# Projection-unit schedule of the selection phase: two half passes over the weight chunks, a reload gap between them, and evacuation moved later in the step pipeline

A Trainium2 kernel in raw Bass, reviewed for correctness before it was run.

## The reference

~~~python
import jax, jax.numpy as jnp
from jax import lax
import numpy as np
D_MODEL = 1024
BATCH = 1
SEQ = 2048
DEPTH = 1
CHUNK = 64
N_META = 16
HEAD_DIM = 64
A_HEADS = 8
A_KV_HEADS = 2
A_WINDOW = 128
A_WINDOW_CHUNKS = A_WINDOW // CHUNK
B_HEADS = 8
B_KV_RANK = 128
IDX_HEADS = 8
IDX_DIM = 64
TOPK_MAX = 256
B_Q_BLOCK = 64
D_FF = -(-8 * D_MODEL // (3 * 256)) * 256
DEEPNORM_ALPHA = (2 * DEPTH) ** 0.25
DEEPNORM_BETA = (8 * DEPTH) ** -0.25
A_Q = A_HEADS * HEAD_DIM
A_KV = A_KV_HEADS * HEAD_DIM
B_Q = B_HEADS * HEAD_DIM
IN_COLS = (A_Q, A_KV, A_KV, B_Q, B_KV_RANK, IDX_HEADS * IDX_DIM, IDX_DIM, IDX_HEADS, 2 * D_MODEL)
IN_WIDTH = sum(IN_COLS)
kernel_name = "hybrid_swa_sink_dsa_gated_deepnorm"
def layer_norm(x, g, b, eps=1e-5):
    xf = x.astype(jnp.float32)
    mu = jnp.mean(xf, axis=-1, keepdims=True)
    xc = xf - mu
    var = jnp.mean(xc * xc, axis=-1, keepdims=True)
    return (xc * lax.rsqrt(var + eps) * g.astype(jnp.float32) + b.astype(jnp.float32)).astype(x.dtype)
def rms_norm(x, g, eps=1e-6):
    xf = x.astype(jnp.float32)
    ms = jnp.mean(xf * xf, axis=-1, keepdims=True)
    return (xf * lax.rsqrt(ms + eps) * g.astype(jnp.float32)).astype(x.dtype)
def alibi_slopes(n):
    return 2.0 ** (-8.0 * jnp.arange(1, n + 1, dtype=jnp.float32) / n)
def chunk_index(pos):
    return jnp.where(pos < N_META, 0, 1 + (pos - N_META) // CHUNK)
def softmax_with_sink(logits, sink):
    sink_col = jnp.broadcast_to(sink, logits.shape[:-1] + (1,))
    p = jax.nn.softmax(jnp.concatenate([logits, sink_col], axis=-1), axis=-1)
    return p[..., :-1]
def swa_sink_attention(q, k, v, sinks):
    B, L, _ = q.shape
    S = L - N_META
    NC = S // CHUNK
    G = A_HEADS // A_KV_HEADS
    WC = A_WINDOW_CHUNKS * CHUNK
    q = q.reshape(B, L, A_KV_HEADS, G, HEAD_DIM) * (HEAD_DIM ** -0.5)
    k = k.reshape(B, L, A_KV_HEADS, HEAD_DIM)
    v = v.reshape(B, L, A_KV_HEADS, HEAD_DIM)
    slopes = alibi_slopes(A_HEADS).reshape(A_KV_HEADS, G)
    sink = sinks.astype(jnp.float32).reshape(A_KV_HEADS, G)[:, :, None, None]
    qm, km, vm = q[:, :N_META], k[:, :N_META], v[:, :N_META]
    pm = jnp.arange(N_META)
    dist_mm = jnp.abs(pm[:, None] - pm[None, :]).astype(jnp.float32)
    s_mm = jnp.einsum('bqkgd,bskd->bkgqs', qm, km).astype(jnp.float32) - slopes[:, :, None, None] * dist_mm
    p_mm = softmax_with_sink(s_mm, sink).astype(v.dtype)
    o_m = jnp.einsum('bkgqs,bskd->bqkgd', p_mm, vm).reshape(B, N_META, A_Q)
    qr = q[:, N_META:].reshape(B, NC, CHUNK, A_KV_HEADS, G, HEAD_DIM)
    kr = k[:, N_META:].reshape(B, NC, CHUNK, A_KV_HEADS, HEAD_DIM)
    vr = v[:, N_META:].reshape(B, NC, CHUNK, A_KV_HEADS, HEAD_DIM)
    def band(t):
        pad = ((0, 0), (A_WINDOW_CHUNKS - 1, 0), (0, 0), (0, 0), (0, 0))
        tp = jnp.pad(t, pad)
        parts = [tp[:, A_WINDOW_CHUNKS - 1 - w: A_WINDOW_CHUNKS - 1 - w + NC] for w in range(A_WINDOW_CHUNKS - 1, -1, -1)]
        return jnp.concatenate(parts, axis=2)
    kb, vb = band(kr), band(vr)
    c_ids = jnp.arange(NC)
    q_off = jnp.arange(CHUNK)
    j_off = jnp.arange(WC)
    m_ids = jnp.arange(N_META)
    dist_meta = (N_META + c_ids[:, None, None] * CHUNK + q_off[None, :, None] - m_ids[None, None, :]).astype(jnp.float32)
    dist_band = jnp.abs((A_WINDOW_CHUNKS - 1) * CHUNK + q_off[:, None] - j_off[None, :]).astype(jnp.float32)
    band_valid = (c_ids[:, None] - (A_WINDOW_CHUNKS - 1) + j_off[None, :] // CHUNK) >= 0
    s_meta = jnp.einsum('bcqkgd,bmkd->bckgqm', qr, km).astype(jnp.float32)
    s_meta = s_meta - slopes[None, :, :, None, None] * dist_meta[:, None, None]
    s_band = jnp.einsum('bcqkgd,bcskd->bckgqs', qr, kb).astype(jnp.float32)
    s_band = s_band - slopes[:, :, None, None] * dist_band
    s_band = jnp.where(band_valid[:, None, None, None, :], s_band, -jnp.inf)
    p = softmax_with_sink(jnp.concatenate([s_meta, s_band], axis=-1), sink).astype(v.dtype)
    o_r = (jnp.einsum('bckgqm,bmkd->bcqkgd', p[..., :N_META], vm)
           + jnp.einsum('bckgqs,bcskd->bcqkgd', p[..., N_META:], vb)).reshape(B, S, A_Q)
    return jnp.concatenate([o_m, o_r], axis=1)
def dsa_mla_attention(q, c_kv, q_idx, k_idx, w_idx, w_uk, w_uv, topk):
    B, L, _ = q.shape
    n_blk = -(-L // B_Q_BLOCK)
    L_pad = n_blk * B_Q_BLOCK
    q_pos = jnp.arange(L_pad)
    q_chunk = chunk_index(q_pos)
    k_chunk = chunk_index(jnp.arange(L))
    slopes = alibi_slopes(B_HEADS)
    k_idx32 = k_idx.astype(jnp.float32)
    def to_blocks(t):
        t = jnp.pad(t, [(0, 0), (0, L_pad - L)] + [(0, 0)] * (t.ndim - 2))
        return jnp.moveaxis(t.reshape((B, n_blk, B_Q_BLOCK) + t.shape[2:]), 1, 0)
    xs = (to_blocks(q.reshape(B, L, B_HEADS, HEAD_DIM)),
          to_blocks(q_idx.reshape(B, L, IDX_HEADS, IDX_DIM)),
          to_blocks(w_idx),
          q_pos.reshape(n_blk, B_Q_BLOCK),
          q_chunk.reshape(n_blk, B_Q_BLOCK))
    def block(args):
        qb, qib, wb, tpos, tchunk = args
        visible = k_chunk[None, :] <= tchunk[:, None]
        rel = jax.nn.relu(jnp.einsum('bqhd,bsd->bqhs', qib.astype(jnp.float32), k_idx32))
        score = jnp.einsum('bqh,bqhs->bqs', wb.astype(jnp.float32), rel)
        score = jnp.where(visible[None], score, -jnp.inf)
        top_val, top_idx = lax.top_k(score, topk)
        valid = top_val > -jnp.inf
        c_sel = jax.vmap(lambda c, i: c[i])(c_kv, top_idx)
        q_lat = jnp.einsum('bqhd,hrd->bqhr', qb, w_uk)
        logits = jnp.einsum('bqhr,bqkr->bhqk', q_lat, c_sel).astype(jnp.float32) * (HEAD_DIM ** -0.5)
        dist = jnp.abs(tpos[None, :, None] - top_idx).astype(jnp.float32)
        logits = logits - slopes[None, :, None, None] * dist[:, None]
        logits = jnp.where(valid[:, None], logits, -jnp.inf)
        p = jax.nn.softmax(logits, axis=-1).astype(c_sel.dtype)
        ctx = jnp.einsum('bhqk,bqkr->bqhr', p, c_sel)
        o = jnp.einsum('bqhr,hrd->bqhd', ctx, w_uv)
        return o.reshape(B, B_Q_BLOCK, B_Q)
    out = lax.map(block, xs)
    return jnp.moveaxis(out, 0, 1).reshape(B, L_pad, B_Q)[:, :L]
def hybrid_layer(h, w_in, b_gate, kv_norm_g, w_uk, w_uv, k_idx_g, k_idx_b, sinks, w_o_a, w_o_b, w_out,
                 ln1_g, ln1_b, w_ff_gate, w_ff_up, w_ff_down, ln2_g, ln2_b, topk):
    proj = h @ w_in
    split_points = np.cumsum(IN_COLS)[:-1].tolist()
    qa, ka, va, qb, cb, qi, ki, wi, gates = jnp.split(proj, split_points, axis=-1)
    y_a = swa_sink_attention(qa, ka, va, sinks) @ w_o_a
    c_kv = rms_norm(cb, kv_norm_g)
    k_idx = layer_norm(ki, k_idx_g, k_idx_b)
    w_idx = wi * (IDX_HEADS ** -0.5 * IDX_DIM ** -0.5)
    y_b = dsa_mla_attention(qb, c_kv, qi, k_idx, w_idx, w_uk, w_uv, topk) @ w_o_b
    g = jax.nn.sigmoid(gates + b_gate)
    g_a, g_b = g[..., :D_MODEL], g[..., D_MODEL:]
    mix = (g_a * y_a + g_b * y_b) @ w_out
    h = layer_norm(DEEPNORM_ALPHA * h + mix, ln1_g, ln1_b)
    ff = (jax.nn.silu(h @ w_ff_gate) * (h @ w_ff_up)) @ w_ff_down
    return layer_norm(DEEPNORM_ALPHA * h + ff, ln2_g, ln2_b)
def setup_inputs(seed: int = 0) -> dict:
    key = jax.random.key(seed)
    ks = jax.random.split(key, 24)
    def nrm(k, shape, scale):
        return jax.random.normal(k, shape, jnp.float32) * scale
    beta = DEEPNORM_BETA
    return {
        "x": nrm(ks[0], (BATCH, SEQ, D_MODEL), 1.0),
        "meta_tokens": nrm(ks[1], (N_META, D_MODEL), 1.0),
        "ln0_g": 1.0 + nrm(ks[2], (D_MODEL,), 0.02),
        "ln0_b": nrm(ks[3], (D_MODEL,), 0.02),
        "w_in": nrm(ks[4], (DEPTH, D_MODEL, IN_WIDTH), D_MODEL ** -0.5),
        "b_gate": nrm(ks[5], (DEPTH, 2 * D_MODEL), 0.02),
        "kv_norm_g": 1.0 + nrm(ks[6], (DEPTH, B_KV_RANK), 0.02),
        "w_uk": nrm(ks[7], (DEPTH, B_HEADS, B_KV_RANK, HEAD_DIM), B_KV_RANK ** -0.5),
        "w_uv": nrm(ks[8], (DEPTH, B_HEADS, B_KV_RANK, HEAD_DIM), B_KV_RANK ** -0.5),
        "k_idx_g": 1.0 + nrm(ks[9], (DEPTH, IDX_DIM), 0.02),
        "k_idx_b": nrm(ks[10], (DEPTH, IDX_DIM), 0.02),
        "sinks": nrm(ks[11], (DEPTH, A_HEADS), 0.5),
        "w_o_a": nrm(ks[12], (DEPTH, A_Q, D_MODEL), A_Q ** -0.5 * beta),
        "w_o_b": nrm(ks[13], (DEPTH, B_Q, D_MODEL), B_Q ** -0.5 * beta),
        "w_out": nrm(ks[14], (DEPTH, D_MODEL, D_MODEL), D_MODEL ** -0.5 * beta),
        "ln1_g": 1.0 + nrm(ks[15], (DEPTH, D_MODEL), 0.02),
        "ln1_b": nrm(ks[16], (DEPTH, D_MODEL), 0.02),
        "w_ff_gate": nrm(ks[17], (DEPTH, D_MODEL, D_FF), D_MODEL ** -0.5),
        "w_ff_up": nrm(ks[18], (DEPTH, D_MODEL, D_FF), D_MODEL ** -0.5),
        "w_ff_down": nrm(ks[19], (DEPTH, D_FF, D_MODEL), D_FF ** -0.5 * beta),
        "ln2_g": 1.0 + nrm(ks[20], (DEPTH, D_MODEL), 0.02),
        "ln2_b": nrm(ks[21], (DEPTH, D_MODEL), 0.02),
    }
def reference(x, meta_tokens, ln0_g, ln0_b, w_in, b_gate, kv_norm_g, w_uk, w_uv, k_idx_g, k_idx_b, sinks,
              w_o_a, w_o_b, w_out, ln1_g, ln1_b, w_ff_gate, w_ff_up, w_ff_down, ln2_g, ln2_b):
    B, S, D = x.shape
    topk = min(TOPK_MAX, S // 4)
    meta = jnp.broadcast_to(meta_tokens[None].astype(x.dtype), (B, N_META, D))
    h = layer_norm(jnp.concatenate([meta, x], axis=1), ln0_g, ln0_b)
    for l in range(DEPTH):
        h = hybrid_layer(h, w_in[l], b_gate[l], kv_norm_g[l], w_uk[l], w_uv[l], k_idx_g[l], k_idx_b[l], sinks[l],
                         w_o_a[l], w_o_b[l], w_out[l], ln1_g[l], ln1_b[l], w_ff_gate[l], w_ff_up[l], w_ff_down[l],
                         ln2_g[l], ln2_b[l], topk)
    return h[:, N_META:]
_drawn_inputs = setup_inputs
def setup_inputs(seed=0):
    import zlib
    import numpy as np
    out = dict(_drawn_inputs(seed))
    spreads = {}
    factors = {'meta_tokens': 8.0,
     'b_gate': 8.0,
     'kv_norm_g': 8.0,
     'k_idx_g': 5.134,
     'k_idx_b': 6.364,
     'sinks': 8.0,
     'ln1_g': 2.748,
     'ln1_b': 2.729,
     'ln2_g': 2.953,
     'ln2_b': 2.749}
    for name, (base, spread) in spreads.items():
        noise = np.random.default_rng([zlib.crc32(name.encode()), seed]).standard_normal(out[name].shape)
        drawn = base * np.exp(spread * noise) if base else spread * noise
        out[name] = __import__('jax').numpy.asarray(drawn.astype(out[name].dtype))
    for name, factor in factors.items():
        out[name] = (out[name] * factor).astype(out[name].dtype)
    return out
~~~

## The kernel before

This version passed the check below.

Parts that the change does not touch are left out, as marked.

~~~python
from contextlib import ExitStack
import concourse.bass as bass
from concourse import mybir
ALU = mybir.AluOpType
ACT = mybir.ActivationFunctionType
AX = mybir.AxisListType.X
F32 = mybir.dt.float32
F32R = mybir.dt.float32r
I32 = mybir.dt.int32
BF16 = mybir.dt.bfloat16
P = 128
D = 1024
KT = D // P
SEQ = 2048
META = 16
L = SEQ + META
CHUNK = 64
HEADS = 8
DH = 64
TOPK = 256
DFF = 2816
FT = DFF // P
GROUP = 512
NG = SEQ // GROUP
TPG = GROUP // P
ALPHA = 2.0 ** 0.25
PAD = CHUNK
LP = L + PAD
BIG = 1e37
START = 1
MARK = -3e38
R_QA, R_KA, R_VA, R_QB, R_CB, R_QI, R_KI, R_WI, R_GATE = 0, 512, 640, 768, 1280, 1408, 1920, 1984, 2048
SPLIT_CHUNKS = 16
GATE_COL = 1992
FIRST_CHUNKS, KEY_CHUNKS = [4, 5, 10, 15, 11, 12, 13, 14], 4
WIN = 2 * CHUNK + CHUNK
WA = META + WIN
TINY, TOP = 2.0 ** -126, 3e38
MANTISSA = 23
EXPONENTS = [64, 32, 16, 8, 4, 2, 1]
ROUNDS = len(EXPONENTS) + 1 + MANTISSA
TILES = SEQ // P
STEPS = TILES * HEADS
WH = WA // 2
PT = 4
IDX_AHEAD = 4 * HEADS
FIRST_STEP, LAST_STEP = -IDX_AHEAD - 5, STEPS - HEADS - 1
SINGLES = 5
WIDEST, RELS = 976, 3
def f32(ap):
    return ap.bitcast(F32)
class Scope(ExitStack):
    def __init__(self, nc, tag):
        super().__init__()
        self.nc, self.tag, self.all_sems = nc, tag, []
    def sb(self, name, shape, dt=F32):
        return self.enter_context(self.nc.sbuf_tensor(f"{self.tag}_{name}", shape, dt))
    def ps(self, name, shape):
        return self.enter_context(self.nc.psum_tensor(f"{self.tag}_{name}", shape, F32))
    def sem(self, name):
        self.all_sems.append(self.enter_context(self.nc.semaphore(f"{self.tag}_{name}")))
        return self.all_sems[-1]
    def begin(self, sp):
        for sem in self.all_sems:
            sp.sem_inc(sem, START)
    def sems(self, name, n=2):
        return [self.sem(f"{name}{i}") for i in range(n)]
def matmul3(pe, out, lhs_hi, lhs_lo, rhs_hi, rhs_lo, start, stop):
    pe.matmul(out, lhs_lo, rhs_hi, start=start, stop=False)
    pe.matmul(out, lhs_hi, rhs_hi, start=False, stop=False)
    return pe.matmul(out, lhs_hi, rhs_lo, start=False, stop=stop)
def make_identity(nc, pool, ident, ready):
    pool.memset(ident[:, :], 0.0)
    pool.drain()
    pool.affine_select(out=ident[:, :], in_=ident[:, :], compare_op=ALU.not_equal, fill=1.0, base=0,
                       pattern=[[-1, P]], channel_multiplier=1).then_inc(ready, 1)
def width(t):
    return META + P * (t + 1)
def blocks(t):
    many = -(-width(t) // 1024)
    size = -(-width(t) // many // META) * META
    return [(a, min(size, width(t) - a)) for a in range(0, width(t), size)]
def unit_order():
    paired, single = OTHERS[:-SINGLES], OTHERS[-SINGLES:]
    order = [(c, g) for c in paired for g in (2, 3)] + [(c, 2) for c in single] + [(c, 3) for c in single]
    order += [(c, 0) for c in OTHERS[:SINGLES]] + [(c, 1) for c in OTHERS[:SINGLES]] + [(c, g) for c in OTHERS[SINGLES:] for g in (0, 1)]
    loads, units = [], []
    for i, (c, g) in enumerate(order):
        if i == 0 or order[i - 1][0] != c:
            loads.append(c)
        units.append((c, g, len(loads) - 1))
    return units, loads
def unit_steps():
    def columns(n):
        m, (t, h), (q, at) = n + IDX_AHEAD, divmod(n, HEADS), divmod(n + HEADS, 2 * HEADS)
        index = width(m // HEADS) + 200 if 0 <= m < STEPS else 0
        tally = 2 * width(2 * q + 2) + 600 if q >= 0 and 2 * q + 2 < TILES else 0
        chosen = [1, 2, 1, 2, 1, 1, 1, 0][h] * width(t + 1) if 0 < t < TILES - 1 else 0
        return 200 + 1.2 * index + tally + chosen
    steps, lead, passed, total = {}, -FIRST_STEP - IDX_AHEAD, 0, sum(columns(n) for n in range(-IDX_AHEAD, LAST_STEP + 1))
    done = 0
    for n in range(FIRST_STEP, LAST_STEP + 1):
        passed += columns(n) if n >= -IDX_AHEAD else 0
        due = n - FIRST_STEP + 1 if n < -IDX_AHEAD else lead + (len(UNITS) - lead) * passed / total + 0.01
        m = n + IDX_AHEAD + 3
        if m >= 0 and m % HEADS == 0 and m < STEPS:
            due = max(due, m // HEADS + 3)
        many = min(int(due), len(UNITS)) - done
        steps[n] = list(range(done, done + many))
        done += many
    return steps
OTHERS = [0, 1, 2, 3, 6, 7, 8, 9] + list(range(SPLIT_CHUNKS, 2 * SPLIT_CHUNKS))
UNITS, LOADS = unit_order()
FIRST_OF_LOAD = {k: min(u for u, x in enumerate(UNITS) if x[2] == k) for k in range(len(LOADS))}
LAST_OF_LOAD = {k: max(u for u, x in enumerate(UNITS) if x[2] == k) for k in range(len(LOADS))}
LAST_OF_GROUP = {g: max(u for u, x in enumerate(UNITS) if x[1] == g) for g in range(NG)}
UNIT_STEPS = unit_steps()
def units_in(n):
    return UNIT_STEPS.get(n, [])
def project_and_select(nc, x, meta_tokens, ln0_g, ln0_b, w_in, b_gate, kv_norm_g, k_idx_g, k_idx_b, h0, proj, v_nat, h_kept, c_kept, dist_kept):
    c_nat_kept, c_hi_kept, c_lo_kept = c_kept
    with Scope(nc, "pj") as s:
        h_hi, h_lo = [s.sb(f"h_hi{u}", [P, KT, GROUP], F32R) for u in range(2)], [s.sb(f"h_lo{u}", [P, KT, GROUP], F32R) for u in range(2)]
        ident = s.sb("ident", [P, P])
        half = s.sb("half", [P, 2])
        raw = [s.sb(f"raw{u}", [P, KT, P]) for u in range(2)]
        id_ready = s.sem("id_ready")
        first_loaded = s.sems("first_loaded")
        of_units = (s.sems("w_loaded"), s.sem("hi_ready"), s.sem("lo_ready"), s.sem("acc_ready"), s.sem("acc_copied"), s.sems("stored", 3), s.sems("h_loaded"),
                    s.sem("g_loaded"), s.sem("key_loaded"), s.sem("nat_ready"), s.sem("square_ready"), s.sem("var_ready"), s.sem("rstd_ready"),
                    s.sem("norm_ready"), s.sem("back_ready"), s.sem("key_hi"), s.sem("key_lo"), s.sem("v_stored"), s.sems("n_stored"), s.sems("c_stored"))
        of_search = (s.sem("iota_ready"), s.sem("wi_loaded"), s.sem("wi_ready"), s.sem("widx_ready"), s.sem("qi_loaded"), s.sem("qi_hi"), s.sem("qi_lo"),
                     s.sem("idx_ready"), s.sem("rel_ready"), s.sem("rel_free"), s.sem("idx_done"), s.sems("count_ready"), s.sems("sign_ready"),
                     s.sems("cand_ready"), s.sems("kth_ready"), s.sem("fix_ready"), s.sem("fix_counted"), s.sem("dist_ready"), s.sem("dist_stored"))
        def columns(chunk):
            first = chunk * P if chunk < SPLIT_CHUNKS else chunk * P - (R_GATE - GATE_COL)
            return w_in[0].rearrange("(k p) c -> p k c", p=P)[:, :, first:first + P]
        with Scope(nc, "ln") as a:
# ... lines 139 to 161 left out
            TOKENS = [(META + P * i, P, P * i) for i in range(TILES)] + [(0, META, None)]
            NT, NF = len(TOKENS), len(FIRST_CHUNKS)
            SUMS = [(g, c) for g in range(NG) for c in range(NF)] + [(NG, c) for c in range(KEY_CHUNKS)]
            def ready_at(g):
                return min(TPG * (g + 1), NT)
            def split_of(tiles, meta, i):
                return tiles[i // TPG % 2][:, :, i % TPG * P:i % TPG * P + P] if i < TILES else meta[:, :, :]
# ... lines 169 to 176 left out
            with nc.Block() as block:
                @block.sync
                def _(sp):
# ... lines 180 to 205 left out
                    for half_cols in range(2):
                        sp.dma_start(v_nat[0:PAD, half_cols * 64:half_cols * 64 + 64], zeros[0:PAD, 0:PAD]).then_inc(zero_stored, 16)
                    done = 0
                    for i in range(NT):
                        if i + 2 < NT:
# ... lines 211 to 218 left out
                        if i >= 2:
                            for _ in sums_behind(i - 2):
                                store_sum(done)
                                done += 1
                        if i == 6:
                            keep(0)
                        if i == 10:
                            keep(1)
                    for k in range(done, len(SUMS)):
                        store_sum(k)
                    for g in range(2):
# ... lines 230 to 288 left out
                def _(pe):
# ... lines 290 to 308 left out
                    pe.wait_ge(id_ready, 1 + START)
                    done = 0
                    for i in range(NT):
                        turn(i)
                        for _ in sums_behind(i):
                            sums(done)
                            done += 1
                    for k in range(done, len(SUMS)):
                        sums(k)
                @block.scalar
                def _(act):
# ... lines 320 to 334 left out
                    def copy_sum(k):
# ... lines 336 to 341 left out
                        act.activation(part[k % 3][:, 0:n], acc[k % 4][:, 0:n], ACT.Copy).then_inc(acc_copied, 1)
                    done = 0
                    for i in range(NT):
                        scale(i)
# ... lines 346 to 349 left out
                        if i >= 2:
                            for _ in sums_behind(i - 2):
                                copy_sum(done)
                                done += 1
                    high_part(NT - 1)
                    for k in range(done, len(SUMS)):
                        copy_sum(k)
            done_with = a.all_sems
        with Scope(nc, "se") as a:
# ... lines 359 to 393 left out
            KEY_TILES = [(j, min(P, L - j)) for j in range(0, L, P)]
            NK = len(KEY_TILES)
            def cuts(t):
                many = 1 if width(t) < 400 else max(2, len(blocks(t)))
                size = -(-width(t) // many // META) * META
                return [(a, min(size, width(t) - a)) for a in range(0, width(t), size)]
            idx_at = {item: i for i, item in enumerate((m, b) for m in range(STEPS) for b in range(len(cuts(m // HEADS))))}
            def index_blocks(m):
                return len(cuts(m // HEADS)) if 0 <= m < STEPS else 0
            def search_a(n, half):
                q, at = divmod(n + HEADS, 2 * HEADS)
# ... lines 405 to 421 left out
            with nc.Block() as block:
                @block.sync
                def _(sp):
# ... lines 425 to 450 left out
                    def store_row(u):
                        chunk, g, k = UNITS[u]
                        col = PAD + META + g * GROUP
                        sp.wait_ge(acc_copied, u + 1 + START)
# ... lines 455 to 471 left out
                    load_qi(1)
                    for n in range(FIRST_STEP, LAST_STEP + 1):
                        m = n + IDX_AHEAD
                        for u in units_in(n):
                            chunk, g, k = UNITS[u]
                            if u == FIRST_OF_LOAD[k] and k + 2 < len(LOADS):
                                load_weights(k + 2)
# ... lines 479 to 491 left out
                        if measured(n - 1) is not None:
                            store_distances(measured(n - 1))
                    store_row(len(UNITS) - 1)
                    for v in range(3):
                        sp.wait_ge(stored[v], 16 * len(range(v, len(UNITS), 3)) + START)
                    sp.wait_ge(v_stored, 16 * NK + START)
                    for u in range(2):
# ... lines 499 to 502 left out
                def _(pool):
# ... lines 504 to 507 left out
                    def low_part(k, quarters=range(4)):
                        for e in quarters:
# ... lines 510 to 513 left out
                            if e == 3:
                                last.then_inc(lo_ready, 1)
                    def low_parts(n, quarters):
                        for u in units_in(n):
                            k = UNITS[u][2]
                            if u == LAST_OF_LOAD[k] and k + 2 < len(LOADS):
                                low_part(k + 2, quarters)
# ... lines 521 to 542 left out
                    def judge(q, c, r):
# ... lines 544 to 560 left out
                        else:
# ... lines 562 to 564 left out
                            if i < MANTISSA - 1:
                                pool.tensor_tensor(one(cand, c), one(base, c), one(step, c), ALU.add).then_inc(cand_ready[c], 1)
                                pool.drain()
                                after = min(i + 2, MANTISSA - 1)
                                pool.tensor_tensor(one(base, c), one(cand, c), steps[:, c, after:after + 1], ALU.subtract)
                            else:
# ... lines 571 to 593 left out
                    def part_a(n, half):
                        q, r = search_a(n, half)
                        if q and r < 0:
                            orient(q, 0)
                        elif q:
                            judge(q, 0, r)
                            if r == ROUNDS - 1:
                                settle_a(q)
                    def part_b(n, half):
                        q, r = search_b(n, half)
                        if n >= 0 and n % (2 * HEADS) == 0 and half == 0 and n:
                            settle_second(n // (2 * HEADS))
                        if q and r < 0:
                            orient(q, 1)
                        elif q:
                            judge(q, 1, r)
                            if r == ROUNDS - 1:
                                settle_first(q)
                    low_part(0)
                    low_part(1)
                    low_index(0)
                    for n in range(FIRST_STEP, LAST_STEP + 1):
                        m = n + IDX_AHEAD
                        for u in units_in(n - 1):
                            if u < NK:
                                inverse_root(u)
                        part_a(n, 0)
                        low_parts(n - 2, [0])
                        part_b(n, 0)
                        low_parts(n - 2, [1])
                        part_a(n, 1)
                        low_parts(n - 2, [2])
                        part_b(n, 1)
                        low_parts(n - 2, [3])
                        if m >= 0 and m % HEADS == 4 and m // HEADS + 1 < TILES:
                            low_index(m // HEADS + 1)
                @block.tensor
                def _(pe):
                    def turn_keys(j):
                        n = KEY_TILES[j][1]
                        pe.wait_ge(key_loaded, 48 * (j + 1) + START)
                        pe.wait_ge(norm_ready, j + START)
                        pe.wait_ge(square_ready, j + START)
                        pe.transpose(nat[0:n, 0:P], cin[:, 0:n], ident[:, :])
                        pe.transpose(nat[0:n, 2 * P:2 * P + DH], kin[:, 0:n], ident[0:DH, 0:DH])
                        pe.transpose(nat[0:n, P:2 * P], vin[:, 0:n], ident[:, :]).then_inc(nat_ready, 1)
                    def turn_back(j):
                        n = KEY_TILES[j][1]
                        pe.wait_ge(norm_ready, j + 1 + START)
                        pe.wait_ge(key_lo, j + START)
                        pe.transpose(back[:, 0:n], cn[j % 2][0:n, :], ident[0:n, 0:n])
                        pe.transpose(back[:, P:P + n], kn[j % 2][0:n, :, :].rearrange("p a d -> p (a d)"), ident[0:n, 0:n]).then_inc(back_ready, 1)
                    def unit(u):
                        chunk, g, k = UNITS[u]
                        pe.wait_ge(lo_ready, k + 1 + START)
                        if u >= 2:
                            pe.wait_ge(acc_copied, u - 1 + START)
                        if g < 2:
# ... lines 652 to 656 left out
                    def index(m, b):
# ... lines 658 to 665 left out
                        for a in range(0, wb, 512):
                            n = min(512, wb - a)
                            cols = slice(a0 + a, a0 + a + n)
                            pe.matmul(big_i[i % 2][:, a:a + n], qi_2[t % 2][:, h, :], ki_hi[:, cols], start=True, stop=False)
# ... lines 670 to 675 left out
                    pe.wait_ge(widx_ready, 1 + START)
                    for n in range(FIRST_STEP, LAST_STEP + 1):
                        m = n + IDX_AHEAD + 2
                        for b in range(index_blocks(m)):
                            index(m, b)
                        for u in units_in(n):
                            if u < NK:
                                turn_keys(u)
# ... lines 684 to 687 left out
                def _(act):
                    def high_part(k):
# ... lines 690 to 694 left out
                        act.activation(w_hi[k % 2][:, :, :], raw[k % 2][:, :, :], ACT.Copy).then_inc(hi_ready, 1)
                    def evacuate(u):
                        chunk, g, k = UNITS[u]
                        act.wait_ge(acc_ready, u + 1 + START)
                        if u >= 3:
# ... lines 700 to 721 left out
                    def high_index(t):
                        act.wait_ge(qi_loaded, 32 * (t + 1) + START)
                        act.activation(qi_2[t % 2][:, :, :], qi[:, :, :], ACT.Copy).then_inc(qi_hi, 1)
                    def rectify(m, b):
                        i = idx_at[m, b]
                        wb = cuts(m // HEADS)[b][1]
# ... lines 728 to 741 left out
                    def tally(q, r):
                        t = 2 * q + 1
                        act.wait_ge(cand_ready[1], ROUNDS * (q - 1) + r + 1 + START)
                        act.activation(junk_s[:, 0:width(t)], score_of(t), ACT.Sign, bias=one(cand, 1), accum_out=one(count, 1)).then_inc(count_ready[1], 1)
                    def part_b(n, half):
                        q, r = search_b(n, half)
                        if q and r < 0:
                            orient(q)
                        elif q:
                            if r == 0:
                                flip(q)
                            tally(q, r)
                    high_part(0)
                    high_part(1)
                    act.wait_ge(wi_ready, 1 + START)
                    act.activation(w_idx[:, :, :], back[:, 0:TILES * HEADS].rearrange("p (t h) -> p t h", h=HEADS), ACT.Copy,
                                   scale=HEADS ** -0.5 * DH ** -0.5)
                    act.activation(bias[:, :], back[:, P:P + SPLIT_CHUNKS], ACT.Copy)
                    act.drain()
                    act.sem_inc(widx_ready, 1)
                    high_index(0)
                    for n in range(FIRST_STEP, LAST_STEP + 1):
                        m = n + IDX_AHEAD
                        part_b(n, 0)
                        for b in range(index_blocks(m + 1))[:1]:
                            rectify(m + 1, b)
                        part_b(n, 1)
                        for b in range(index_blocks(m + 1))[1:]:
                            rectify(m + 1, b)
                        for u in units_in(n - 1):
                            k = UNITS[u][2]
                            evacuate(u)
                            if 0 < u <= NK:
                                high_keys(u - 1)
                            if u == LAST_OF_LOAD[k] and k + 2 < len(LOADS):
                                high_part(k + 2)
                        for u in units_in(n):
                            if u < NK:
                                squares(u)
                        if m >= 0 and m % HEADS == 3 and m // HEADS + 1 < TILES:
                            high_index(m // HEADS + 1)
                    for u in units_in(LAST_STEP):
                        evacuate(u)
                @block.vector
                def _(dve):
                    def normalize(j):
                        n = KEY_TILES[j][1]
                        dve.wait_ge(square_ready, j + 1 + START)
                        dve.bn_stats(stats[0:n, :], nat[0:n, 2 * P:2 * P + DH])
                        dve.drain()
                        dve.bn_aggr(mean_var[0:n, :], stats[0:n, :])
                        dve.drain()
                        dve.tensor_scalar(var_eps[0:n, 1:2], mean_var[0:n, 1:2], 1e-5, None, ALU.add)
                        dve.tensor_scalar(var_eps[0:n, 0:1], square[0:n, :], 1.0 / P, 1e-6, ALU.mult, ALU.add)
                        dve.drain()
                        dve.sem_inc(var_ready, 1)
                        dve.wait_ge(rstd_ready, j + 1 + START)
                        if j >= 2:
                            dve.wait_ge(n_stored[j % 2], 16 * (j // 2) + START)
                        if j >= 2:
                            dve.wait_ge(back_ready, j - 1 + START)
                        dve.scalar_tensor_tensor(out=cn[j % 2][0:n, :], in0=nat[0:n, 0:P], scalar=rstd[0:n, 0:1], in1=cg[0:n, :], op0=ALU.mult, op1=ALU.mult)
                        dve.tensor_scalar(kn[j % 2][0:n, 1, :], nat[0:n, 2 * P:2 * P + DH], mean_var[0:n, 0:1], rstd[0:n, 1:2], ALU.subtract, ALU.mult)
                        dve.drain()
                        dve.tensor_tensor(kn[j % 2][0:n, 1, :], kn[j % 2][0:n, 1, :], kg[0:n, :], ALU.mult)
                        dve.drain()
                        dve.tensor_tensor(kn[j % 2][0:n, 0, :], kn[j % 2][0:n, 1, :], kb[0:n, :], ALU.add)
# ... lines 809 to 922 left out
                        dve.scalar_tensor_tensor(out=dist[:, 0:w], in0=query_key[:, 0:w], scalar=float(P * t), in1=hidden[:, 0:w], op0=ALU.add, op1=ALU.max)
                        dve.drain()
                        dve.scalar_tensor_tensor(out=dist[:, w - P:w], in0=query_key[:, w - P:w], scalar=float(-P * t), in1=dist[:, w - P:w],
                                                 op0=ALU.subtract, op1=ALU.max, reverse0=True)
                        dve.drain()
                        dve.sem_inc(dist_ready, 1)
                    def part_a(n, half):
                        q, r = search_a(n, half)
                        if q and r < 0:
                            orient(q)
                        elif q:
                            if r == 0:
                                flip(q)
                            tally(q, r)
                    dve.wait_ge(iota_ready, 1 + START)
                    dve.tensor_copy(query_key[:, :], ints)
                    dve.drain()
                    dve.wait_ge(widx_ready, 1 + START)
                    dve.wait_ge(g_loaded, 48 + START)
                    for n in range(FIRST_STEP, LAST_STEP + 1):
                        m = n + IDX_AHEAD
                        if measured(n) is not None and n > 0:
                            distances(measured(n))
                        part_a(n, 0)
                        for u in units_in(n - 2):
                            if 0 < u <= NK:
                                low_keys(u - 1)
                        for u in units_in(n - 1):
                            if u < NK:
                                normalize(u)
                        t, at = selected(n)
                        if t:
                            select(t, at, 0)
                        for b in range(index_blocks(m))[:1]:
                            sum_index(m, b)
                        part_a(n, 1)
                        for b in range(index_blocks(m))[1:]:
                            sum_index(m, b)
                        if index_blocks(m) and m % HEADS == HEADS - 1:
                            hide(m // HEADS)
                        if t:
                            select(t, at, 1)
                        if n == -15:
                            first_pair()
                        if measured(n) is not None and n < 0:
                            distances(measured(n))
def attention(nc, proj, v_nat, w_uk, w_uv, sinks, attn, c_kept, dist_kept):
    c_nat_kept, c_hi_kept, c_lo_kept = c_kept
    with Scope(nc, "at") as s:
# ... lines 972 to 1011 left out
        def fours(t):
            keys_of = [(a, min(P, width(t) - a)) for a in range(0, width(t), P)]
            return [keys_of[a:a + 4] for a in range(0, len(keys_of), 4)]
        def transposed_in(n):
# ... lines 1016 to 1027 left out
        def log_blocks(n):
            return len(blocks(n // HEADS)) if n < STEPS else 0
        turn_order, log_order = [], [("log", n, b) for n in range(2) for b in range(log_blocks(n))] + [("log", 2, 0)]
        for n in range(STEPS):
            t, h = divmod(n, HEADS)
            turn_order += transposed_in(n)[0] + transposed_in(n)[1]
            if h == 1:
                log_order.append(("window", t, 0))
            log_order += [("log", n + 2, b) for b in range(1, log_blocks(n + 2))[:1]]
            if h == 1:
                log_order.append(("window", t, 1))
            log_order += [("log", n + 2, b) for b in range(2, log_blocks(n + 2))]
            if n + 3 < STEPS:
                log_order.append(("log", n + 3, 0))
        turn_order += [("out", TILES - 1, 0), ("out", TILES - 1, 1)]
        turn_at = {item: divmod(i, 2)[::-1] for i, item in enumerate(turn_order)}
        pt_at = {item: divmod(i, PT)[::-1] for i, item in enumerate(x for x in turn_order if x[0] != "out")}
        log_at = {item: i for i, item in enumerate(log_order)}
        misc_order = [("absorbed", 0, 0), ("absorbed", 0, 1)]
        for t in range(TILES):
            misc_order += [("product_b", t - 1)] * (t > 0) + [("absorbed", t + 1, 0), ("absorbed", t + 1, 1)] * (t + 1 < TILES)
            misc_order.append(("product_a", t))
        misc_order.append(("product_b", TILES - 1))
        misc_at = {item: i for i, item in enumerate(misc_order)}
        def of_parity(tile, n):
            return tile[:, :, :].rearrange("p (j e) q -> p j e q", e=2)[:, :, n, :]
        with nc.Block() as block:
# ... lines 1055 to 1118 left out
            def _(pool):
# ... lines 1120 to 1153 left out
                scale_query(0)
                for n in range(STEPS):
                    t, h = divmod(n, HEADS)
                    if h == 0 and t:
# ... lines 1158 to 1170 left out
            def _(pe):
# ... lines 1172 to 1184 left out
                def logits(n, b):
# ... lines 1186 to 1194 left out
                    for a in range(0, wb, 512):
                        m = min(512, wb - a)
                        cols = slice(a0 + a, a0 + a + m)
                        last = matmul3(pe, big_l[i % 2][:, a:a + m], ql_hi[t % 2][:, h, :], ql_lo[t % 2][:, h, :], c_hi[:, cols], c_lo[:, cols], True, True)
# ... lines 1199 to 1208 left out
                def transpose(item):
# ... lines 1210 to 1220 left out
                    else:
                        for m, (a, rows) in enumerate(fours(n // HEADS)[f]):
                            last = pe.transpose(turn[u][0:rows, m * P:m * P + P], u_b[n % 3][:, a:a + rows], ident[:, :])
                    last.then_inc(turn_ready[u], 1)
                def weigh(item):
# ... lines 1226 to 1240 left out
                    else:
                        w = width(n // HEADS)
                        for m, (a, rows) in enumerate(fours(n // HEADS)[f]):
                            last = pe.matmul(ctx[:, 0, :], c_nat[0:rows, a:a + P], p_t[v][0:rows, m, :], start=(a == 0), stop=(a + rows == w))
                    last.then_inc(pt_free[v], 1)
# ... lines 1246 to 1266 left out
                logits(2, 0)
                for n in range(STEPS):
                    t, h = divmod(n, HEADS)
                    turned, weighed = transposed_in(n), weighed_in(n)
# ... lines 1271 to 1302 left out
                    for b in range(2, log_blocks(n + 2)):
                        logits(n + 2, b)
                    if n + 3 < STEPS:
                        logits(n + 3, 0)
                for item in transposed_in(STEPS - 1)[1]:
                    weigh(item)
                transpose_output(0, TILES - 1)
# ... lines 1310 to 1312 left out
            def _(act):
# ... lines 1314 to 1326 left out
                def window_exp(t, n):
# ... lines 1328 to 1333 left out
                    last.then_inc(exp_a, 1)
                def evacuate(item):
                    u, k = turn_at[item]
                    v, kv = pt_at[item]
                    kind, n, f = item
                    four = fours(n // HEADS)[f] if kind == "latent" else [(0, WH)] * 4
                    rows, many = four[0][1], len(four)
                    act.wait_ge(turn_ready[u], k + 1 + START)
                    act.wait_ge(pt_free[v], kv + START)
                    act.activation(p_t[v][0:rows, 0:many, :], turn[u][0:rows, 0:many * P].rearrange("p (m q) -> p m q", m=many),
                                   ACT.Copy).then_inc(turn_free[u], 1)
                def evacuate_context(n):
# ... lines 1346 to 1393 left out
            def _(dve):
# ... lines 1395 to 1411 left out
                def latent(n, b):
# ... lines 1413 to 1424 left out
                    dve.tensor_tensor_reduce(u_b[n % 3][:, a0:a0 + wb], big_l[i % 2][:, 0:wb], dist[t % 2][:, a0:a0 + wb], 2.0 ** -(h + 1),
                                             min_b[:, c, b - 1:b] if b else TOP, ALU.add, ALU.min, min_b[:, c, b:b + 1]).then_inc(log_free, 1)
                    if b + 1 == len(blocks(t)):
                        dve.drain()
# ... lines 1429 to 1479 left out
def mix_and_ffn(nc, proj, attn, h0, h1_turned_d, h1_nat, w_o_a, w_o_b, w_out, ln1_g, ln1_b, w_gate, w_up, w_down, ln2_g, ln2_b, out):
    with Scope(nc, "ff") as s:
# ... lines 1482 to 1512 left out
        FEED = [NG - 1] + list(range(NG - 1))
# ... lines 1514 to 1540 left out
        with nc.Block() as block:
# ... lines 1542 to 1763 left out
            def _(dve):
# ... lines 1765 to 1767 left out
                def mix(g, n):
# ... lines 1769 to 1777 left out
                    if KT * g + n >= 2:
                        dve.wait_ge(mix_lo_ready, KT * g + n - 1 + START)
                    dve.tensor_tensor(mixed[u][:, :], part_a[:, :], part_b[:, :], ALU.add).then_inc(mix_ready, 1)
                    dve.drain()
                def add(tile, a):
# ... lines 1783 to 1787 left out
                def add1(g):
                    dve.wait_ge(h0_loaded, 16 * (g + 1) + START)
                    for a in range(TPG):
                        dve.wait_ge(sums_ready, TPG * g + a + 1 + START)
                        add(resid[g % 2], a)
                def normalize(stage, tile, a, done):
                    for b in range(2):
                        dve.bn_stats(stats[:, a, b, :], tile[:, a, b * 512:b * 512 + 512])
# ... lines 1796 to 1803 left out
                    dve.scalar_tensor_tensor(out=tile[:, a, :], in0=tile[:, a, :], scalar=rstd[:, a:a + 1], in1=ln[1][:, :],
                                             op0=ALU.mult, op1=ALU.add).then_inc(done, 1)
                def low_h1(a):
                    for b in range(2):
# ... lines 1808 to 1876 left out
            def _(pe):
# ... lines 1878 to 1888 left out
                def mix(g, n):
# ... lines 1890 to 1893 left out
                    turned(bank[:, 2 * pair + 1, :], n % 2, 4, 4, att_hi, att_lo, 4, KT * g + 4 if n == 0 else None).then_inc(w_used[n % 2], 1)
                def natural(u, first, last_one, hi, lo, at, order=range(TPG), free=None):
                    for a in order:
                        if free is not None:
# ... lines 1898 to 1953 left out
def build(nc, x, meta_tokens, ln0_g, ln0_b, w_in, b_gate, kv_norm_g, w_uk, w_uv, k_idx_g, k_idx_b, sinks, w_o_a, w_o_b,
          w_out, ln1_g, ln1_b, w_ff_gate, w_ff_up, w_ff_down, ln2_g, ln2_b, out, phases=4):
    h0 = nc.dram_tensor("h0", (L, D), F32, kind="Internal").ap()
    proj = nc.dram_tensor("proj", (4096, LP), F32, kind="Internal").ap()
    v_nat = nc.dram_tensor("v_nat", (LP, P), F32, kind="Internal").ap()
    attn = nc.dram_tensor("attn", (D, SEQ), F32, kind="Internal").ap()
    h_kept = nc.dram_tensor("h_kept", (2, 2, P, KT * GROUP), F32, kind="Internal").ap()
    c_kept = (nc.dram_tensor("c_nat_kept", (L, P), F32, kind="Internal").ap(), nc.dram_tensor("c_hi_kept", (P, L), F32, kind="Internal").ap(),
              nc.dram_tensor("c_lo_kept", (P, L), F32, kind="Internal").ap())
    dist_kept = nc.dram_tensor("dist_kept", (TILES, P, L), F32, kind="Internal").ap()
# ... lines 1964 to 1966 left out
    if phases > 3:
        h1_turned = nc.dram_tensor("h1_turned", (NG - 1, 2, P, KT * 2 * P), F32, kind="Internal").ap()
        h1_nat = nc.dram_tensor("h1_nat", (NG - 1, P, TPG * D), F32, kind="Internal").ap()
        mix_and_ffn(nc, proj, attn, h0, h1_turned, h1_nat, w_o_a[0], w_o_b[0], w_out[0], ln1_g, ln1_b, w_ff_gate[0], w_ff_up[0], w_ff_down[0],
                    ln2_g, ln2_b, out)
_INS = ["x", "meta_tokens", "ln0_g", "ln0_b", "w_in", "b_gate", "kv_norm_g", "w_uk", "w_uv", "k_idx_g", "k_idx_b", "sinks",
        "w_o_a", "w_o_b", "w_out", "ln1_g", "ln1_b", "w_ff_gate", "w_ff_up", "w_ff_down", "ln2_g", "ln2_b"]
def kernel(**inputs):
# ... lines 1975 to 1979 left out
    for name in _INS:
        a = np.ascontiguousarray(inputs[name])
        arrays[f"in_{name}"] = a
        args.append(nc.dram_tensor(f"in_{name}", a.shape, mybir.dt.from_np(a.dtype), kind="ExternalInput").ap())
    args.append(nc.dram_tensor("out_0", (1, SEQ, D), F32, kind="ExternalOutput").ap())
# ... lines 1985 to 1988 left out
~~~

## The change

Each weight chunk is now loaded once for token groups 2 and 3 and once for groups 0 and 1, which cuts the weight loads from 58 to 48. A gap of `RELOAD_STEPS` steps between the halves leaves time to bring the kept groups back into the two `h_hi`/`h_lo` slots. The scalar engine evacuates a unit two steps after its matmuls instead of one, ahead of the second search half, so it should find the accumulator already finished. The low weight parts, the low keys, the lead and the key lookahead each move by one step to match.

~~~diff
--- before.py
+++ after.py
@@ -43,10 +43,10 @@
 STEPS = TILES * HEADS
 WH = WA // 2
 PT = 4
 IDX_AHEAD = 4 * HEADS
-FIRST_STEP, LAST_STEP = -IDX_AHEAD - 5, STEPS - HEADS - 1
-SINGLES = 5
+FIRST_STEP, LAST_STEP = -IDX_AHEAD - 6, STEPS - HEADS - 1
+RELOAD_STEPS = 3
 WIDEST, RELS = 976, 3
 def f32(ap):
     return ap.bitcast(F32)
 class Scope(ExitStack):
@@ -80,35 +80,33 @@
     many = -(-width(t) // 1024)
     size = -(-width(t) // many // META) * META
     return [(a, min(size, width(t) - a)) for a in range(0, width(t), size)]
 def unit_order():
-    paired, single = OTHERS[:-SINGLES], OTHERS[-SINGLES:]
-    order = [(c, g) for c in paired for g in (2, 3)] + [(c, 2) for c in single] + [(c, 3) for c in single]
-    order += [(c, 0) for c in OTHERS[:SINGLES]] + [(c, 1) for c in OTHERS[:SINGLES]] + [(c, g) for c in OTHERS[SINGLES:] for g in (0, 1)]
-    loads, units = [], []
-    for i, (c, g) in enumerate(order):
-        if i == 0 or order[i - 1][0] != c:
-            loads.append(c)
-        units.append((c, g, len(loads) - 1))
-    return units, loads
+    units = [(c, g, k) for k, c in enumerate(OTHERS) for g in (2, 3)]
+    return units + [(c, g, len(OTHERS) + k) for k, c in enumerate(OTHERS) for g in (0, 1)], 2 * OTHERS
 def unit_steps():
     def columns(n):
         m, (t, h), (q, at) = n + IDX_AHEAD, divmod(n, HEADS), divmod(n + HEADS, 2 * HEADS)
         index = width(m // HEADS) + 200 if 0 <= m < STEPS else 0
         tally = 2 * width(2 * q + 2) + 600 if q >= 0 and 2 * q + 2 < TILES else 0
         chosen = [1, 2, 1, 2, 1, 1, 1, 0][h] * width(t + 1) if 0 < t < TILES - 1 else 0
         return 200 + 1.2 * index + tally + chosen
     steps, lead, passed, total = {}, -FIRST_STEP - IDX_AHEAD, 0, sum(columns(n) for n in range(-IDX_AHEAD, LAST_STEP + 1))
-    done = 0
+    done = half_done = 0
     for n in range(FIRST_STEP, LAST_STEP + 1):
         passed += columns(n) if n >= -IDX_AHEAD else 0
         due = n - FIRST_STEP + 1 if n < -IDX_AHEAD else lead + (len(UNITS) - lead) * passed / total + 0.01
-        m = n + IDX_AHEAD + 3
+        m = n + IDX_AHEAD + 4
         if m >= 0 and m % HEADS == 0 and m < STEPS:
             due = max(due, m // HEADS + 3)
         many = min(int(due), len(UNITS)) - done
+        if done < len(UNITS) // 2:
+            many = min(many, len(UNITS) // 2 - done)
+        if done == len(UNITS) // 2 and n <= half_done + RELOAD_STEPS:
+            many = 0
         steps[n] = list(range(done, done + many))
         done += many
+        half_done = n if done <= len(UNITS) // 2 and many else half_done
     return steps
 OTHERS = [0, 1, 2, 3, 6, 7, 8, 9] + list(range(SPLIT_CHUNKS, 2 * SPLIT_CHUNKS))
 UNITS, LOADS = unit_order()
 FIRST_OF_LOAD = {k: min(u for u, x in enumerate(UNITS) if x[2] == k) for k in range(len(LOADS))}
@@ -617,15 +615,15 @@
                         for u in units_in(n - 1):
                             if u < NK:
                                 inverse_root(u)
                         part_a(n, 0)
-                        low_parts(n - 2, [0])
+                        low_parts(n - 3, [0])
                         part_b(n, 0)
-                        low_parts(n - 2, [1])
+                        low_parts(n - 3, [1])
                         part_a(n, 1)
-                        low_parts(n - 2, [2])
+                        low_parts(n - 3, [2])
                         part_b(n, 1)
-                        low_parts(n - 2, [3])
+                        low_parts(n - 3, [3])
                         if m >= 0 and m % HEADS == 4 and m // HEADS + 1 < TILES:
                             low_index(m // HEADS + 1)
                 @block.tensor
                 def _(pe):
@@ -764,25 +762,26 @@
                         m = n + IDX_AHEAD
                         part_b(n, 0)
                         for b in range(index_blocks(m + 1))[:1]:
                             rectify(m + 1, b)
-                        part_b(n, 1)
-                        for b in range(index_blocks(m + 1))[1:]:
-                            rectify(m + 1, b)
-                        for u in units_in(n - 1):
+                        for u in units_in(n - 2):
                             k = UNITS[u][2]
                             evacuate(u)
                             if 0 < u <= NK:
                                 high_keys(u - 1)
                             if u == LAST_OF_LOAD[k] and k + 2 < len(LOADS):
                                 high_part(k + 2)
+                        part_b(n, 1)
+                        for b in range(index_blocks(m + 1))[1:]:
+                            rectify(m + 1, b)
                         for u in units_in(n):
                             if u < NK:
                                 squares(u)
                         if m >= 0 and m % HEADS == 3 and m // HEADS + 1 < TILES:
                             high_index(m // HEADS + 1)
-                    for u in units_in(LAST_STEP):
-                        evacuate(u)
+                    for n in (LAST_STEP - 1, LAST_STEP):
+                        for u in units_in(n):
+                            evacuate(u)
                 @block.vector
                 def _(dve):
                     def normalize(j):
                         n = KEY_TILES[j][1]
@@ -943,9 +942,9 @@
                         m = n + IDX_AHEAD
                         if measured(n) is not None and n > 0:
                             distances(measured(n))
                         part_a(n, 0)
-                        for u in units_in(n - 2):
+                        for u in units_in(n - 3):
                             if 0 < u <= NK:
                                 low_keys(u - 1)
                         for u in units_in(n - 1):
                             if u < NK:
~~~

## The check

The check is the build for the chip, then a run in the instruction-level simulator with its race detector on. The run must end, and the outputs must be finite and agree with the reference within bounds. The ways it can end:

A. it passes
B. a data race: two accesses to the same memory (SBUF, PSUM or DRAM) that nothing orders, a PSUM bank conflict among them
C. a semaphore race: a wait that different increments can meet, or an increment or clear that is not ordered with a wait and can change what the wait sees
D. deadlock or hang: instructions wait on each other for ever, whether the build finds the cycle, the simulator stops, or the run times out
E. NaN or inf turns up in an output or on the way
F. wrong values: finite, but they differ from the reference by more than the check allows
G. a read of memory that was never written or still holds another tile's data, or an access out of bounds
H. the build refuses the kernel: no space, an operand or instruction that the hardware rules do not allow, or a check of the builder such as low-precision accumulation
I. the chip stops the program with an error

## The review, before the run

**Order of risk.** This is raw Bass with in-order engine queues. The main risk is therefore a queue that waits for something another queue reaches only after a later step of the first. Moving evacuation from `units_in(n - 1)` to `units_in(n - 2)` uses up slack, so the schedule has to be counted.

**Accumulator ring.** PE runs `pe.wait_ge(acc_copied, u - 1 + START)`, so unit u needs units 0..u-2 evacuated. ACT evacuates a unit of step n at step n+2, after `rectify(m + 1, b)` of its first block. That block is index n+2+33 = n+35, which PE issues at step n+1 (`m = n + IDX_AHEAD + 2`). A third unit in one PE step therefore waits for an evacuation that sits behind an index of the next PE step. Before the change, evacuation was at n+1 behind index n+34, which PE had already issued at step n, so no unit's evacuation sat behind an index of the next PE step.

**Units per step.** `UNITS` has 96 entries and `lead` is 6. The sum of `columns` over steps -32..119 is 714758.4, so each column is worth 90/714758.4 units.
- Through step 59 the sum is 329152, so due is 47.46.
- Through step 60 it is 336070, so due is 48.33. Unit 47 is emitted, `done` = 48 and `half_done` = 60.
- Steps 61, 62 and 63 are forced to `many = 0`, but `due` keeps growing.
- Through step 64 the sum is 362858, so due is 51.70. `many` = 51 - 48 = 3, and nothing caps it.

Step 64 therefore holds units 48, 49 and 50. The result does not hang on rounding: due grows by 3.37 from step 60 to step 64, so the catch-up is at least three units.

**Consequence at step 64.**
- PE issues index(98), unit 48 and unit 49. Unit 50 then waits for 49 evacuations, the last being unit 48.
- ACT reaches `evacuate(48)` at step 66, after `rectify(99, 0)`. Tile 12 has two index blocks, so that call exists.
- Index(99) is on PE at step 65, behind unit 50.

PE waits for ACT and ACT waits for PE. Pool, DVE and SP then run dry behind them.

**Checked and found safe.**
- Lead: one unit per step from -38 to -33. `turn_back(u-1)` needs `low_keys(u-2)`, now at DVE n+2, which needs ACT n+1. That needs only index work PE issued at step n before the turn. `normalize(u)` needs `turn_keys(u)`, issued earlier in the same PE step.
- **Key tiles:** units 0..17 never share a step, because the lead issues one per step and the rate after it stays below 0.6 there. The raised lookahead `IDX_AHEAD + 4` matches the later `low_keys`.
- Weights: unit u, first of load k, needs `low_part(k)` at Pool, three steps after unit u-3. With unit u-3 at step n-2 or earlier this is Pool n+1 or earlier, which PE's issued indices can feed. Unit 4 at -34 needs Pool step -34, which is reachable.
- Load 25 for unit 50: its low part follows unit 47 (step 60), at Pool step 63, so it is not what blocks.
- Three index blocks occur only for tile 15. Their PE wait reaches ACT s+1's first block, with no `squares` left by then.
- Tail: `for n in (LAST_STEP - 1, LAST_STEP)` evacuates the last two steps, so every unit is copied once.
- The `h_hi`/`h_lo` reload is hidden, but it has semaphores (`h_loaded`) and three idle steps.
- Numerics, shapes and PSUM placement are unchanged. Reordering evacuation on ACT leaves the semaphore guards intact, so a race is unlikely.

The place that deserves the least trust is the uncapped `many = min(int(due), len(UNITS)) - done` after the gap, combined with evacuation two steps late and behind the next index block.

Chances: A 4%, B 2%, C 1%, D 90%, E 0.5%, F 1%, G 0.5%, H 0.5%, I 0.5%.
Forecast: D.

## The result

The version deadlocked.

~~~text
DeadlockException: Deadlock detected!
simulate(): machine quiescent with 7 timeline(s) still parked — deadlock:
  core 0 I-11172: parked on SemWait { wait: SyncWait { sync_type: semaphore, id: 136, ant_name: Some("pj_idx_ready"), wait_mode: sem_ge_imm, wait_value: Some(184), wait_reg: None }, receive_overhead_ns: 4 }
  core 0 I-13298: parked on SemWait { wait: SyncWait { sync_type: semaphore, id: 137, ant_name: Some("pj_rel_ready"), wait_mode: sem_ge_imm, wait_value: Some(184), wait_reg: None }, receive_overhead_ns: 7 }
  core 0 I-13299: parked on DeviceAcquire { device: Engine { engine: DVE, component: WAIT_STAGE }, role: OTHER, parts: DeviceParts { mask: 65535, mode: 0 } }
  core 0 I-2457: parked on SemWait { wait: SyncWait { sync_type: semaphore, id: 108, ant_name: Some("pj_acc_copied"), wait_mode: sem_ge_imm, wait_value: Some(50), wait_reg: None }, receive_overhead_ns: 0 }
  core 0 I-4841: parked on SemWait { wait: SyncWait { sync_type: semaphore, id: 141, ant_name: Some("pj_count_ready1"), wait_mode: sem_ge_imm, wait_value: Some(135), wait_reg: None }, receive_overhead_ns: 35 }
  core 0 I-4842: parked on DeviceAcquire { device: Engine { engine: Pool, component: WAIT_STAGE }, role: OTHER, parts: DeviceParts { mask: 65535, mode: 0 } }
  core 0 I-8350: parked on SemWait { wait: SyncWait { sync_type: semaphore, id: 108, ant_name: Some("pj_acc_copied"), wait_mode: sem_ge_imm, wait_value: Some(50), wait_reg: None }, receive_overhead_ns: 12 }
  Core 0: ACT waits for PE, PE waits for ACT.
  The program has branches, so an instruction said to be still to come may never run.
  Core 0: ACT is stuck at I-11172 (EventSemaphore, just before kernel.py:729): pj_idx_ready (Sem136) is 183 and must be >= 184. PE I-8379 (Matmult, kernel.py:668) would add 1, but comes 28 instructions after I-8350, where PE is stuck; 65 more instructions would add to it.
  Core 0: PE is stuck at I-8350 (EventSemaphore, just before kernel.py:69): pj_acc_copied (Sem108) is 49 and must be >= 50. ACT I-11176 (Activation, kernel.py:700) would add 1, but comes 3 instructions after I-11172, where ACT is stuck; 47 more instructions would add to it.
  Core 0: PL is stuck at I-4841 (TensorScalarPtr, kernel.py:545): pj_count_ready1 (Sem141) is 134 and must be >= 135. ACT I-11187 (Activation, kernel.py:743) would add 1, but comes 10 instructions after I-11172, where ACT is stuck; 90 more instructions would add to it.
[cut]
~~~

## The repair

A later version passed the same check. Against the failing version:

~~~diff
--- before.py
+++ after.py
@@ -88,30 +88,28 @@
         m, (t, h), (q, at) = n + IDX_AHEAD, divmod(n, HEADS), divmod(n + HEADS, 2 * HEADS)
         index = width(m // HEADS) + 200 if 0 <= m < STEPS else 0
         tally = 2 * width(2 * q + 2) + 600 if q >= 0 and 2 * q + 2 < TILES else 0
         chosen = [1, 2, 1, 2, 1, 1, 1, 0][h] * width(t + 1) if 0 < t < TILES - 1 else 0
         return 200 + 1.2 * index + tally + chosen
     steps, lead, passed, total = {}, -FIRST_STEP - IDX_AHEAD, 0, sum(columns(n) for n in range(-IDX_AHEAD, LAST_STEP + 1))
     done = half_done = 0
     for n in range(FIRST_STEP, LAST_STEP + 1):
         passed += columns(n) if n >= -IDX_AHEAD else 0
-        due = n - FIRST_STEP + 1 if n < -IDX_AHEAD else lead + (len(UNITS) - lead) * passed / total + 0.01
+        due = n - FIRST_STEP + 1 if n < -IDX_AHEAD else lead + (len(UNITS) - lead) * passed / total + 0.01 + (n >= LAST_STEP - 8)
         m = n + IDX_AHEAD + 4
         if m >= 0 and m % HEADS == 0 and m < STEPS:
             due = max(due, m // HEADS + 3)
-        many = min(int(due), len(UNITS)) - done
-        if done < len(UNITS) // 2:
-            many = min(many, len(UNITS) // 2 - done)
+        many = min(int(due) - done, 1, len(UNITS) - done)
         if done == len(UNITS) // 2 and n <= half_done + RELOAD_STEPS:
             many = 0
         steps[n] = list(range(done, done + many))
         done += many
-        half_done = n if done <= len(UNITS) // 2 and many else half_done
+        half_done = n if many and done == len(UNITS) // 2 else half_done
     return steps
 OTHERS = [0, 1, 2, 3, 6, 7, 8, 9] + list(range(SPLIT_CHUNKS, 2 * SPLIT_CHUNKS))
 UNITS, LOADS = unit_order()
 FIRST_OF_LOAD = {k: min(u for u, x in enumerate(UNITS) if x[2] == k) for k in range(len(LOADS))}
 LAST_OF_LOAD = {k: max(u for u, x in enumerate(UNITS) if x[2] == k) for k in range(len(LOADS))}
 LAST_OF_GROUP = {g: max(u for u, x in enumerate(UNITS) if x[1] == g) for g in range(NG)}
 UNIT_STEPS = unit_steps()
 def units_in(n):
     return UNIT_STEPS.get(n, [])
~~~

## Which parts matter

Each of these was run through the same check:

- only the part of the repair at lines 97 to 97 (from `due = n - FIRST_STEP + 1 if n < -IDX_AHEAD else lead + (len(UNITS) - l`) of the failing version: deadlocked, as before
- only the part of the repair at lines 101 to 103 (from `many = min(int(due), len(UNITS)) - done`) of the failing version: passed the check
- only the part of the repair at lines 108 to 108 (from `half_done = n if done <= len(UNITS) // 2 and many else half_done`) of the failing version: deadlocked, as before

## Why

**The fault.** Two changed pieces combine. The schedule stops for `RELOAD_STEPS` and then catches up without a limit, through `many = min(int(due), len(UNITS)) - done`. The scalar engine now evacuates `units_in(n - 2)`, after `rectify(m + 1, b)` of the first block.

**The step with three units.** `due` grows in proportion to `columns(n)` even while `many = 0`.
- At step 60 `due` is 48.33. Unit 47 goes out, `done` is 48 and `half_done` is 60.
- Steps 61 to 63 issue nothing.
- At step 64 `due` is 51.70, so `many` is 3: units 48, 49 and 50. The clamp `if done < len(UNITS) // 2` no longer applies.

**Order on each queue.**
- PE, step 64: `index(98)`, then units 48, 49 and 50. `index(99)` follows only at step 65, since `m = n + IDX_AHEAD + 2`.
- ACT, step 66: after `part_b(66, 0)` comes `rectify(99, 0)`, since m + 1 = 66 + 33, then `evacuate(48)`.

PE at unit 50 executes `pe.wait_ge(acc_copied, u - 1 + START)`, a wait for 50. This needs unit 48 copied. ACT holds that copy behind `rectify(99, 0)`, which needs `index(99)`. PE holds `index(99)` behind unit 50. Neither moves.

**The message agrees with these counts.**
- `pj_acc_copied` is 49: `START` plus units 0 to 47.
- Tiles 0 and 1 have one cut and tiles 2 to 14 have two, so item (99, 0) is number 16 + 2 · 83 = 182, and 182 + 1 + `START` = 184. `pj_idx_ready` is 183: items 0 to 181, the last of m = 98.
- The tool places PE's next increment 28 instructions after the PE wait, and ACT's 3 instructions after the ACT wait.
- I-2457 also waits for `pj_acc_copied` 50, which matches `store_row(48)`. The vector engine's wait on `pj_rel_ready` and Pool's on `pj_count_ready1` fit the stopped ACT.

**The repair.** The deciding lines are 101 to 103. `many = min(int(due) - done, 1, len(UNITS) - done)` passed alone. With one unit per step, unit u at step n needs unit u-2, issued at step n-2 or earlier. ACT evacuates that at step n or earlier, behind at most index n + 33, which PE issues at step n-1. The cycle cannot form, so this cures this fault and does not merely silence the check. The removed half clamp becomes redundant, because steps of one cannot jump over `done` = 48.

The other two parts each still deadlocked alone:
- The `(n >= LAST_STEP - 8)` term acts only from step 111, long after step 64.
- The new `half_done` line gives the same value where it is used, since the old one also holds the step at which `done` became 48.

**Not settled.** By the same counting, two units per step would also be free of this cycle, and evacuating `units_in(n - 1)` again would be another way out. Both are not run. Whether the uncapped schedule would meet further trouble after step 64 was not reached.

## On a chip

Yes: the cycle lies in the program order of the PE and ACT queues and their semaphore waits, so on a chip the kernel would hang and be ended by the execution timeout. This rests on the code and the tool's message, and on the Trainium skill's page "Debugging Trainium Hangs", which names an unsatisfiable set of dependencies or semaphore waits as a cause of hangs.

## The review in hindsight

The review was right, and the trace bears out its numbers: unit 50 waiting for `acc_copied`, `evacuate(48)` behind `rectify(99, 0)`, and `index(99)` behind unit 50. Two steps decided it.

The first was to state the invariant of the accumulator ring in steps: "A third unit in one PE step therefore waits for an evacuation that sits behind an index of the next PE step." This turned the question of a hang into a question about the schedule table.

The second was to evaluate `unit_steps()` through the reload gap instead of taking the average rate, which gave three units at step 64. It also kept the wait for load 25 apart from the cause. The trace agrees, because PE had passed `lo_ready` and stood at `acc_copied`.

No real flaw stands out.

## What to carry to other kernels

When a consumer's work is moved later in a step pipeline, write down for each wait which earlier instruction on the other queue must come first, and count how many items per step the remaining slack allows. When a schedule is computed from a running quota, evaluate it just after any forced pause: if the quota keeps growing and nothing caps it, the first free step takes the whole backlog. A cap per step should be checked against that slack, and the steps that remain must still issue every item; here a cap of one alone made the check pass.
